# A change to a kernel

A Trainium2 kernel in raw Bass. Each change is traced through the code before it is run; then its result is given, and at the end why.

## The inputs

From the reference program:

~~~python
D_MODEL = 1024
BATCH = 1
SEQ = 128
DEPTH = 2
DEC_BATCH = 1
DEC_SEQ = 256
PAST_LEN = 128
GRID_W = 64
N_EVEN = (DEPTH + 1) // 2
N_ODD = DEPTH // 2
RMS_EPS = 1e-6
NEG_INF = -1e30
SSD_INNER = D_MODEL
SSD_HEADDIM = 64
SSD_HEADS = SSD_INNER // SSD_HEADDIM
SSD_GROUPS = 2
SSD_STATE = 128
SSD_CONV = 5
SSD_CHUNK = 128
SSD_XBC = SSD_INNER + 2 * SSD_GROUPS * SSD_STATE
HY_CH = D_MODEL
HY_ORDER = 2
HY_SHORT = 3
HY_BANDS = 16
HY_FEAT = 1 + 2 * HY_BANDS
HY_HID = 64
HY_MIN_DECAY = abs(math.log(1e-2) / 1.5)
HY_MAX_DECAY = abs(math.log(1e-2) / 0.3)
EVEN_IN = SSD_INNER + SSD_XBC + SSD_HEADS + 3 * HY_CH
EVEN_OUT = SSD_INNER + HY_CH
HEAD_DIM = 64
NA_HEADS = D_MODEL // 128
NA_WIDTH = NA_HEADS * HEAD_DIM
NA_WIN_R = 8
NA_WIN_C = 16
NA_QCB = 16
NA_KCB = NA_QCB + NA_WIN_C
MLA_HEADS = D_MODEL // 128
MLA_Q_RANK = D_MODEL // 4
MLA_KV_RANK = D_MODEL // 8
MLA_NOPE = 64
MLA_ROPE = 32
MLA_V = 64
MLA_QK = MLA_NOPE + MLA_ROPE
ROPE_FREQS = MLA_ROPE // 4
MOE_GROUPS = 4
~~~

The reference program's inputs, by name, type and shape:

~~~text
x_prompt: float32 [1, 128, 1024]
x_sample: float32 [1, 256, 1024]
state_ssd: float32 [1, 1, 2, 16, 64, 128]
cache_na_k: float32 [1, 1, 8, 128, 64]
cache_na_v: float32 [1, 1, 8, 128, 64]
cache_mla_ckv: float32 [1, 1, 128, 128]
cache_mla_krope: float32 [1, 1, 128, 32]
c: float32 [1, 1024]
c_ctx: float32 [1024]
w_ada: float32 [2, 1024, 6144]
b_ada: float32 [2, 6144]
norm_mix: float32 [2, 1024]
norm_ffn: float32 [2, 1024]
norm_final: float32 [1024]
ev_w_in: float32 [1, 1024, 5648]
ev_conv_w: float32 [1, 5, 1536]
ev_conv_b: float32 [1, 1536]
ssd_A_log: float32 [1, 2, 16]
ssd_dt_bias: float32 [1, 2, 16]
ssd_d: float32 [1, 16]
ssd_norm: float32 [1, 1024]
hy_conv_w: float32 [1, 3, 3072]
hy_conv_b: float32 [1, 3072]
hy_w1: float32 [1, 33, 64]
hy_b1: float32 [1, 64]
hy_w2: float32 [1, 64, 64]
hy_b2: float32 [1, 64]
hy_w3: float32 [1, 64, 4096]
hy_freq: float32 [1, 2, 64]
hy_bias: float32 [1, 2, 1024]
ev_w_out: float32 [1, 2048, 1024]
od_w_in: float32 [1, 1024, 1952]
mla_q_norm: float32 [1, 256]
mla_w_uq: float32 [1, 256, 768]
mla_kv_norm: float32 [1, 128]
mla_w_ukv: float32 [1, 128, 1024]
na_rel_bias: float32 [1, 8, 15, 31]
od_w_out: float32 [1, 1024, 1024]
moe_w_gr: float32 [2, 1024, 4]
moe_b_gr: float32 [2, 4]
moe_w_er: float32 [2, 1024, 32]
moe_b_er: float32 [2, 32]
moe_w_gate: float32 [2, 32, 1024, 256]
moe_w_up: float32 [2, 32, 1024, 256]
moe_w_down: float32 [2, 32, 256, 1024]
~~~

## The kernel

This version passes the check below. Parts that the changes do not touch are left out, as marked.

~~~python
from contextlib import ExitStack
import math
import numpy as np
import concourse.bass as bass
from concourse import mybir
F32 = mybir.dt.float32
I32 = mybir.dt.int32
BF16 = mybir.dt.bfloat16
ALU = mybir.AluOpType
ACT = mybir.ActivationFunctionType
AX_X = mybir.AxisListType.X
P = 128
D = 1024
KD = D // P
LP, LS = 128, 256
T = LP + LS
NT = T // P
# ... lines 18 to 24 left out
HY_TAPS, HY_HID, HY_FEAT, HY_BANDS = 3, 64, 33, 16
COL_XBC, COL_DT, COL_HY = D, D + XBC, D + XBC + HEADS
AH, AD = 8, 64
GRID_W, WIN_R, WIN_C = 64, 8, 16
ROPE = 32
QK = AD + ROPE
QR = 256
E, PERG, NG, HID = 32, 8, 4, 256
CAP = 64
AHEAD = 2
# ... lines 35 to 72 left out
def bank_plan():
    j = []
    def job(name, by, block=None, bank=None):
        j.append((name, by, block, bank))
# ... lines 77 to 142 left out
        for t, bank in ((0, 6), (2, 7), (1, 6)):
# ... lines 144 to 187 left out
    def moe(l):
# ... lines 189 to 193 left out
        by_token(1)
        job(("lg", l, 2), "dve")
        by_token(2)
# ... lines 197 to 204 stand in the diff
        job(("lat", c), "act", ("od", 3) if c == 3 else None)
    for c in range(8):
        job(("qk", c), "act", ("od", c // 4) if c % 4 == 3 else None)
# ... lines 208 to 221 left out
    for n in range(-2, len(TURNS) + 1):
# ... lines 223 to 226 left out
            job(("turned", n, 0), "act", None, 4)
            job(("turned", n, 1), "dve", None, 5)
        if n >= 1:
# ... lines 230 to 235 stand in the diff
assert len(JOB) == len(PLAN)
TAKER = [by for _, by, _, _ in PLAN]
RANK = [TAKER[:i].count(TAKER[i]) + 1 for i in range(len(PLAN))]
# ... lines 239 to 241 left out
def bank_order():
    at, held, banks, prior = 7, {}, [], []
    for i, (_, _, _, bank) in enumerate(PLAN):
        if bank is None:
            bank = at = (at + 1) % (ADA_BANK if i < JOB[("ada", 1, 11)] else 8)
# ... lines 247 to 253 left out
ROWS = [[("c_ctx", 8), ("c", 8), ("norm_mix", 16), ("norm_ffn", 16), ("norm_final", 8), ("ssd_norm", 8),
# ... lines 255 to 257 left out
for i, tile in enumerate(ROWS):
    at = 0
    for name, n in tile:
        PAR[name] = i * P + at
        at += n
# ... lines 263 to 265 left out
C_ID, C_GT, C_LE, C_LT, C_GE, C_ONE = (i * P for i in range(6))
# ... lines 267 to 288 left out
        to = [w[:h] for pair in both for w in pair]
# ... lines 290 to 323 left out
def build_kernel(nc, A, K, outs):
    with ExitStack() as ctx:
        sems = {}
        def S(name):
            if name not in sems:
                sems[name] = ctx.enter_context(nc.semaphore(name))
            return sems[name]
# ... lines 331 to 333 left out
        xR = sb("xR", [P, NT, D])
# ... lines 335 to 341 left out
        scr = sb("scr", [P, 624])
# ... lines 343 to 346 left out
        psum = ctx.enter_context(nc.psum_tensor("bank", [P, 8, 512], F32))
        banks = [psum[:, i, :] for i in range(8)]
        gates_d = nc.dram_tensor("gates", (2, 2, 2, D), F32).ap()
        rows_d = [nc.dram_tensor("rows%d" % l, (T, D), F32).ap() for l in range(2)]
        outs_d = [nc.dram_tensor("expert_rows%d" % l, (2 * T, D), F32).ap() for l in range(2)]
        ident = cst[:, C_ID:C_ID + P]
        after, upto = cst[:, C_GT:C_GT + P], cst[:, C_LE:C_LE + P]
        before, since = cst[:, C_LT:C_LT + P], cst[:, C_GE:C_GE + P]
        ones = cst[:, C_ONE:C_ONE + P]
        def area(at, *shape):
            n = int(np.prod(shape))
            assert at + n <= 19744, (at, shape)
            v = ar[:, at:at + n]
            if len(shape) == 2:
                v = v.rearrange("p (a b) -> p a b", a=shape[0])
            if len(shape) == 3:
                v = v.rearrange("p (a b c) -> p a b c", a=shape[0], b=shape[1])
            return v
# ... lines 365 to 374 left out
        nrs = small[:, -3:]
# ... lines 376 to 467 left out
        xs = hview[:, 0:2048].rearrange("p (b n) -> p b n", b=2)
        sg = hview[:, 2048:2560].rearrange("p (b n) -> p b n", b=2)
        hid = hview[:, 2560:3072].rearrange("p (b n) -> p b n", b=2)
        xsT, hidT, ob = area(0, 2, D), area(2048, 2, HID), area(2560, 2, D)
        htok = area(0, NT, D)
        onehots = [area(at, NT, T // 2).bitcast(BF16) for at in (3072, 3968)]
        rmask = area(3648, NT, E)
        rtok = area(3744, 2, NT * E).bitcast(BF16).rearrange("p c (t e x) -> p c t e x", t=NT, x=2)
# ... lines 476 to 483 stand in the diff
        rsc_g, rsc_e = rsc[:, 1000:1012], rsc[:, 1020:1023]
        efirst, thr = small[:, 0:E], small[:, E:E + ROUNDS]
        tokin, tilestart = small[:, E + ROUNDS:E + ROUNDS + 1], small[:, E + ROUNDS + 1:E + ROUNDS + 1 + NT]
        tie = small[:, E + ROUNDS + 1 + NT:E + ROUNDS + 1 + NT + PERG]
        tbli = scr[:, 512:608].bitcast(I32)
        scati = rsc[:, 1100:1196].bitcast(I32)
        idxc = scr[:, 608:612].bitcast(I32)
        ysw = scr[:, 612:618]
# ... lines 492 to 498 left out
        def wide(h):
            return slice(h * 512, (h + 1) * 512)
        done = S("pe_done")
        taken = {x: S(x + "_took") for x in ("act", "dve", "act_first", "dve_first")}
        def full(eng, *name):
            eng.wait_ge(done, JOB[name] + 1)
        def took(eng, *name):
            i = JOB[name]
            if TAKER[i] == "none" and name[0] == "U":
                i += 1
            if TAKER[i] != "none":
                eng.wait_ge(taken[TAKER[i]], RANK[i])
        def bank(*name):
            return banks[BANK[JOB[name]]]
# ... lines 513 to 546 left out
        def expert_full(eng, l, n, s, part):
            if s is None:
                eng.wait_ge(S("afull%d_%d" % (l, part)), 16)
            else:
                m = ring_turn(n)
                eng.wait_ge(S("efull%d_%d" % (l, 3 * s + part)), 16 * ((m - s) // 2 + 1) if isinstance(n, int) else 8 * (m - s) + 16)
# ... lines 553 to 557 left out
        def _(sp):
            for t in range(NT):
                src = A["x_prompt"][0] if t == 0 else A["x_sample"][0, (t - 1) * P:t * P, :]
                sp.dma_start(xR[:, t, :], src).then_inc(S("x_in"), 16)
            def static_load(k, first_after_experts):
                s = k % NSLOT
                if k == len(FIRST) - 1:
                    sp.wait_ge(done, JOB[LAST_SPEC_S] + 1)
                elif k == SSD_NEXT:
                    sp.wait_ge(done, JOB[("y", NT - 1, 3)] + 1)
                elif k >= NSLOT and not first_after_experts:
                    sp.wait_ge(done, LAST_USE[LOADS[k - NSLOT]] + 1)
                sp.dma_start(block_view(LOADS[k]), block_source(LOADS[k])).then_inc(S("full%d" % s), 16)
            def expert_source(l, pair, part):
                name = ("moe_w_gate", "moe_w_up", "moe_w_down")[part]
                src = A[name][l].rearrange("(q e) (p k) n -> q p e (k n)", e=2, p=P)
# ... lines 574 to 576 left out
            def ahead_load(l, part):
                if part == 2:
                    sp.wait_ge(done, JOB[("xn", "ffn%d" % l, NT - 1, 1)] + 1)
                elif l == 0:
                    sp.wait_ge(done, JOB[LAST_UTK if part == 0 else LAST_INV] + 1)
                else:
                    sp.wait_ge(done, JOB[LAST_MIXED] + 1)
                    sp.wait_ge(S("cache_out"), 64)
                sp.dma_start(halves(ahead[part]), expert_source(l, AHEAD, part)).then_inc(S("afull%d_%d" % (l, part)), 16)
            def first_load(l, m, part):
                s = 3 * m + part
                last = max(k for k in range(len(FIRST) if l == 0 else len(LOADS)) if k % NSLOT == s)
                if l == 0 and s == HY_SLOTS[0]:
                    sp.wait_ge(done, JOB[LAST_SPEC_S] + 1)
                elif l == 0 and s == HY_LENT:
                    sp.wait_ge(done, JOB[LAST_INV] + 1)
                elif l == 1 and s >= 3:
                    sp.wait_ge(done, JOB[(("vm", 3), LAST_SCORES_NA, LAST_MIXED)[s - 3]] + 1)
                elif LAST_USE[LOADS[last]] is None:
                    sp.wait_ge(S("wout_used"), LOADS[last][1] + 1)
                else:
                    sp.wait_ge(done, LAST_USE[LOADS[last]] + 1)
                sp.dma_start(halves(expert_part(m, part)), expert_source(l, m, part)).then_inc(S("efull%d_%d" % (l, s)), 16)
            def next_load(l, m, s, pair, parts):
                gone = m - 1 if isinstance(m, int) and m < AHEAD + 2 else m
                for part in parts:
                    sp.wait_ge(S(("g_done%d", "gu_done%d", "down_done%d")[part] % l), gone)
                    sp.dma_start(halves(expert_part(s, part)), expert_source(l, pair, part)).then_inc(S("efull%d_%d" % (l, 3 * s + part)), 16)
            def expert_loads(l):
                if l == 0:
                    ahead_load(l, 0)
                    first_load(l, 1, 0)
                    static_load(n1 - 1, False)
                    first_load(l, 1, 1)
                    ahead_load(l, 1)
                    first_load(l, 1, 2)
                    for part in range(3):
                        first_load(l, 0, part)
                else:
                    first_load(l, 0, 0)
                    for part in range(3):
                        first_load(l, 1, part)
                    for part in range(2):
                        ahead_load(l, part)
                    for part in (1, 2):
                        first_load(l, 0, part)
                ahead_load(l, 2)
                up, down = (0, 1), (2,)
                next_load(l, 2, 0, 3, up)
                next_load(l, 3, 1, 4, up)
                next_load(l, 2, 0, 3, down)
                next_load(l, 3, 1, 4, down)
                next_load(l, 4, 0, 5, up)
                r = trips(sp, l)
                with sp.Fori(2, r - 1) as i:
                    for b in range(2):
                        next_load(l, 2 * i + b + 1, 1 - b, (2 * i + b + 2) % PAIRS, up)
# ... lines 634 to 639 stand in the diff
                    sp.wait_ge(S("rows_in"), 16 * sum(len(t) for t in ROWS))
# ... lines 641 to 653 stand in the diff
            def open_bank(*name):
                i = state["i"]
                assert PLAN[i][0] == name, (PLAN[i][0], name)
                state["i"] += 1
                if PRIOR[i] is not None:
                    took(pe, *PLAN[PRIOR[i]][0])
                return banks[BANK[i]]
            def mm(out, lhsT, rhs, start, stop_):
                return nc.tensor.matmul(out, lhsT, rhs, start=start, stop=stop_, skip_group_check=True)
# ... lines 663 to 673 left out
            def ada(l, b0):
                for b in (b0, b0 + 1):
                    ps = open_bank("adaw", l, b)
                    first = ADA_ENDS[min(e for e in ADA_ENDS if e >= (l, b))]
                    at = 22 - 2 * (b - first)
# ... lines 679 to 682 left out
                    for k in range(KD):
                        g = k % 4
                        last = nc.tensor.matmul(ps[32 * g:32 * g + 32, :], conds[l][:, k, at:at + 32],
# ... lines 686 to 758 left out
            for t in range(NT):
# ... lines 760 to 762 left out
                mm(ps[:, 2 * HEADS:4 * HEADS], ones, dta[:, t, :, :].rearrange("p d h -> p (d h)"), True, True).then_inc(done, 1)
# ... lines 764 to 840 left out
            def tokens(b, o):
                src = u0T if o == 0 else p1T
# ... lines 843 to 1001 left out
            def moe(l):
# ... lines 1003 to 1013 left out
                mm(ps[:, 2 * E:(NT + 1) * E], ones, mask[:, 0:2 * E], False, True).then_inc(done, 1)
# ... lines 1015 to 1032 left out
                def turn(n, b):
                    pe.wait_ge(S("gather%d_%d" % (l, b)), 16 * ((n - b) // 2 + 1) if isinstance(n, int) else 8 * (n - b) + 16)
# ... lines 1035 to 1064 left out
                def down(n, b):
# ... lines 1066 to 1068 left out
                    if not (isinstance(n, int) and n == 0):
                        pe.wait_ge(s["d_act"], n)
                        pe.wait_ge(s["d_dve"], n)
                    w = expert_part(rs, 2).rearrange("p (e k n) -> p e k n", e=2, n=D)
# ... lines 1073 to 1095 left out
                gate_up(n, 1)
                down(n - 1, 0)
                turn_hidden(n, 1)
                down(n, 1)
# ... lines 1100 to 1105 stand in the diff
                m, col = (QK, QR + P - AD) if c == 3 else (P, c * P)
                for k in range(KD):
                    last = mm(bank("lat", c)[0:m, t0 * P:t1 * P], lat_w[:, k, col:col + m], hT[:, k, t0 * P:t1 * P], k == 0, k == KD - 1)
                return last
# ... lines 1110 to 1125 left out
            for c in range(8):
# ... lines 1127 to 1129 left out
                if c == 2:
# ... lines 1131 to 1133 left out
                    mm(ps[:, 0:T], ones, sqkv, True, True).then_inc(done, 1)
# ... lines 1135 to 1235 left out
        def _(act):
            A_ = nc.scalar.activation
            act.dma_start(cst[:, :], K["k_cst"]).then_inc(S("cst_in"), 16)
            for i, tile in enumerate(ROWS):
                at = 0
                for name, n in tile:
                    src = A[name]
                    if len(src.shape) == 1:
                        src = src.rearrange("(r p) -> r p", p=P)
                    elif len(src.shape) == 2:
                        src = src.rearrange("a (r p) -> (a r) p", p=P)
                    else:
                        src = src.rearrange("a b (r p) -> (a b r) p", p=P)
# ... lines 1249 to 1264 left out
            def scale(which, t):
# ... lines 1266 to 1356 left out
            def take_state(d):
# ... lines 1358 to 1364 left out
                if d == 0:
                    for i in range(2):
                        for g in range(2):
                            full(act, "sinit", i, g)
                            A_(sent[:, 3 * i, g * 512:(g + 1) * 512], bank("sinit", i, g)[:, :], ACT.Copy).then_inc(taken["act"], 1)
# ... lines 1370 to 1390 left out
            def take_filters(turn, b, o):
                for s, x, t in HY_FILTERS:
                    full(act, "PQ", b, o, s, x, t)
                    A_(filt(turn, s, x, t), bank("PQ", b, o, s, x, t)[:, :], ACT.Copy).then_inc(taken["act"], 1)
            act.wait_ge(S("const"), 2)
            conditions(1)
            for c in range(3 * KD):
# ... lines 1398 to 1404 left out
                A_(hpad[:, c % 2, 2 + LP:2 + T], ps[:, LP:T], ACT.Copy).then_inc(taken["act"], 1)
                if ("hy", c // KD, c % KD) in F_AFTER:
# ... lines 1407 to 1409 left out
                    src = farg[0:HY_HID, :] if i == 0 else farg
                    A_(dst, src, ACT.Sin).then_inc(S("fsin"), 1)
# ... lines 1412 to 1415 left out
                if (c // KD, c % KD) == GATES_AFTER:
                    for l in range(2):
                        full(act, "gr", l)
                        A_(gstage[0:KD, l, :], bank("gr", l)[0:KD, :], ACT.Copy).then_inc(taken["act"], 1)
# ... lines 1420 to 1424 left out
            for turn, (b, o) in enumerate(HYO):
                for t in (0, 2, 1):
                    full(act, "utk", b, o, t)
                    A_(ut[:, t, :], bank("utk", b, o, t)[:, :], ACT.Copy).then_inc(taken["act"], 1)
# ... lines 1429 to 1433 left out
                A_(him[0], bank("H", b, o, 1)[:, :], ACT.Copy).then_inc(taken["act"], 1)
# ... lines 1435 to 1437 left out
                A_(gsin, bank("G", b, o, 2)[:, :], ACT.Copy).then_inc(taken["act"], 1)
            def moe(l):
# ... lines 1440 to 1454 left out
                for t in range(NT):
                    if t == 1:
                        take_logits(l, 2)
                    for h in range(2):
                        full(act, "htk", l, t, h)
                        A_(htok[:, t, wide(h)], bank("htk", l, t, h)[:, :], ACT.Copy).then_inc(taken["act"], 1)
                    took(act, "htk", l, t, 1)
                    act.dma_start(rows_d[l][cols(t), :], htok[:, t, :]).then_inc(S("rows_out"), 16)
# ... lines 1463 to 1468 left out
                s = {x: S("%s%d" % (x, l)) for x in
                     ("x_ps", "x_act", "x_dve", "gu_done", "silu", "hid", "ht_done", "ht_act", "down_done", "d_act", "d_dve")}
                def take_rows(n, b):
                    act.wait_ge(s["x_ps"], n + 1)
                    A_(xsT[:, b, 0:512], banks[0][:, :], ACT.Copy).then_inc(s["x_act"], 1)
                def take_gate(n, b):
                    act.wait_ge(s["gu_done"], n + 1)
                    if not (isinstance(n, int) and n < 2):
                        act.wait_ge(s["hid"], n - 1)
                    A_(sg[:, b, :], banks[2 + b][:, 0:HID], ACT.Silu).then_inc(s["silu"], 1)
                def take_hidden(n, b):
                    act.wait_ge(s["ht_done"], n + 1)
                    if not (isinstance(n, int) and n < 2):
                        act.wait_ge(s["down_done"], n - 1)
                    A_(hidT[:, b, :], banks[4][:, 0:HID], ACT.Copy).then_inc(s["ht_act"], 1)
                def take_down(n, b, stored):
                    act.wait_ge(s["down_done"], n + 1)
                    act.wait_ge(S("stored%d_%d" % (l, b)), stored)
                    A_(ob[:, b, 0:512], banks[5][:, :], ACT.Copy).then_inc(s["d_act"], 1)
# ... lines 1488 to 1499 left out
                take_gate(n, 1)
                take_down(n - 1, 0, 16 * (r - 1))
                take_hidden(n, 1)
# ... lines 1503 to 1510 stand in the diff
                        squares(t, h)
                weigh(0)
                weigh(1)
                measure(0)
                weigh(2)
                if l == 0:
                    scale("mix1", 0)
                measure(1)
                if l == 0:
                    scale("mix1", 1)
# ... lines 1521 to 1523 left out
            scale("mix1", 2)
            take_scaled("mix1", 1)
            take_scaled("mix1", 2)
            for c in range(4):
                m = QK if c == 3 else P
                full(act, "lat", c)
                A_(latT[0:m, c, :], bank("lat", c)[0:m, 0:T], ACT.Copy).then_inc(taken["act"], 1)
# ... lines 1531 to 1534 left out
            for c in range(8):
                full(act, "qk", c)
                dst = qT[:, c, :] if c < 4 else kT[:, c - 4, 0:T]
                A_(dst, bank("qk", c)[:, 0:T], ACT.Copy).then_inc(taken["act"], 1)
                if c == 2:
                    root("q", QR)
                    full(act, "ss", "kv")
                    A_(rkv, bank("ss", "kv")[:, 0:T], ACT.Sqrt, bias=eps[:, 0:1], scale=1.0 / P).then_inc(taken["act"], 1)
            full(act, "mctx")
            A_(ckvT[:, T:T + P], bank("mctx")[:, 0:P], ACT.Copy)
# ... lines 1545 to 1549 left out
            A_(krto, bank("ckvtok")[:, P:P + QK], ACT.Copy).then_inc(taken["act"], 1)
# ... lines 1551 to 1553 left out
            for h in range(AH):
                full(act, "qm", h)
                A_(qmT[0:QK, h, :], bank("qm", h)[0:QK, 0:T], ACT.Copy).then_inc(taken["act"], 1)
                full(act, "km", h)
                A_(kmT[0:AD, h, :], bank("km", h)[0:AD, :], ACT.Copy).then_inc(taken["act"], 1)
            for t in range(4):
                full(act, "vm", t)
                A_(vm[:, t, :], bank("vm", t)[:, :], ACT.Copy).then_inc(taken["act"], 1)
            for t in range(NT):
                full(act, "v", t)
                A_(vtok[:, t, :], bank("v", t)[:, :], ACT.Copy).then_inc(taken["act"], 1)
            full(act, "ktok")
            A_(ktok, bank("ktok")[:, :], ACT.Copy).then_inc(taken["act"], 1)
            full(act, "kctx")
            A_(kT[:, :, T:T + P], bank("kctx")[:, :].rearrange("p (c n) -> p c n", c=4), ACT.Copy).then_inc(taken["act"], 1)
# ... lines 1569 to 1571 left out
            def exps(n):
                kind, i, g = TURNS[n]
                b, w = n % 3, (1 if i == "p" else 3) * P
                scale = (AD if kind == "na" else QK) ** -0.5
# ... lines 1576 to 1581 left out
            def take_turned(n):
# ... lines 1583 to 1586 left out
                A_(probT[n % 2][:, 0, 0:w], bank("turned", n, 0)[:, 0:w], ACT.Copy).then_inc(taken["act"], 1)
            def take_mixed(n):
# ... lines 1589 to 1591 left out
                A_(oT[:, (0 if kind == "na" else 4) + g, q0:q0 + P], bank("mixed", n)[:, 0:P], ACT.Copy).then_inc(taken["act"], 1)
# ... lines 1593 to 1600 left out
            for t in range(NT):
                dst = outs[0][0] if t == 0 else outs[1][0, (t - 1) * P:t * P, :]
                for h in range(2):
                    act.wait_ge(S("fin%d" % t), h + 1)
                    act.dma_start(dst[:, wide(h)], xR[:, t, wide(h)]).then_inc(S("y_out"), 16)
# ... lines 1606 to 1608 left out
        def _(dve):
            TT, TS, STT = nc.vector.tensor_tensor, nc.vector.tensor_scalar, nc.vector.scalar_tensor_tensor
# ... lines 1611 to 1615 left out
            def take(ins):
                ins.then_inc(taken["dve"], 1)
# ... lines 1618 to 1621 left out
            def ada(l, b0):
                if (l, b0 + 1) in ADA_ENDS:
# ... lines 1624 to 1628 left out
                    take(TT(mod[:, l, 4 * first:4 * (first + n), :].rearrange("p (b m) v -> p b m v", m=4), sums,
# ... lines 1630 to 1634 left out
            def gain(i, l, name, chunk0, last_block):
                took(dve, "ada", l, last_block)
                g = par[:, PAR[name] + l * KD:PAR[name] + (l + 1) * KD]
                STT(out=gmod[:, i, :, :], in0=mod[:, l, chunk0:chunk0 + KD, :], scalar=1.0, in1=over(g, 2),
                    op0=add, op1=mult).then_inc(S("gain"), 1)
                dve.wait_ge(S("gain"), i + 1)
            def root(which, t):
                i = NORMS.index(which)
                dve.wait_ge(S("xrt"), NT * i + t + 1)
                nc.vector.reciprocal(nrs[:, t:t + 1], nrs[:, t:t + 1]).then_inc(S("xrs"), 1)
                dve.wait_ge(S("xrs"), NT * i + t + 1)
                if which != "final":
                    TS(xn[which][:, t, 512:D], xR[:, t, 512:D], nrs[:, t:t + 1], None, mult).then_inc(S("xn1"), 1)
# ... lines 1648 to 1652 left out
                    last = TS(hT[:, 4 + c, cols(t)], bank("xn", which, t, 1)[:, cols(c)], gmod[:, i, 4 + c, v:v + 1],
                              mod[:, l, chunk0 + 4 + c, v:v + 1], mult, add)
                last.then_inc(taken["dve_first" if i == 0 else "dve"], 1)
            def add_gated(name, l, t, h):
# ... lines 1657 to 1663 stand in the diff
            nc.vector.memset(conds[0], 0.0)
            nc.vector.memset(cpad, 0.0).then_inc(S("const"), 1)
            dve.wait_ge(S("d2_in"), 16)
# ... lines 1667 to 1683 left out
            take(last)
            took(dve, "dt")
            STT(out=dtw[:, 1, :], in0=dtw[:, 0, :], scalar=-1.0, in1=dtw[:, 0, :], op0=mult, op1=ALU.min).then_inc(S("dt_abs"), 1)
# ... lines 1687 to 1693 left out
            link(STT(out=dts.rearrange("p d t h -> p (d t h)"), in0=dtw[:, 0, :], scalar=0.0, in1=dtw[:, 5, :], op0=ALU.max, op1=add))
            for d in range(2):
                last = STT(out=dta[:, :, d, :], in0=dts[:, d, :, :], scalar=-1.0, in1=over(arow[:, d, :], NT, False), op0=mult, op1=mult)
            last.then_inc(S("dta"), 1)
            n = T + PAD
            for c in range(KX):
# ... lines 1700 to 1702 left out
                src, acc = cpad[:, c % 2, :], cacc[:, c % 2, 0:n]
# ... lines 1704 to 1721 left out
            def enter_state(d):
                src, dst, t = ((0, 1, 1), (3, 2, 2))[d]
# ... lines 1724 to 1774 left out
            for k in range(KD):
                STT(out=szT[:, k, :], in0=szT[:, k, :], scalar=col("ssd_norm", k), in1=rstd, op0=mult, op1=mult).then_inc(S("yn"), 1)
# ... lines 1777 to 1796 left out
            for c in range(3 * KD):
                q, k = divmod(c, KD)
                took(dve, "hy", q, k)
                src, acc = hpad[:, c % 2, :], hacc[:, c % 2, 0:n]
# ... lines 1801 to 1842 left out
            def spectrum(turn, b, o, s, k):
# ... lines 1844 to 1851 left out
                y0, y1 = yspec[i][:, 0, :], yspec[i][:, 1, :]
# ... lines 1853 to 1889 left out
            def moe(l):
# ... lines 1891 to 1968 left out
                take(RED(tb, bank("tbl", l)[:, 0:192].rearrange("p (r x) -> p r x", x=2), AX_X, add))
# ... lines 1970 to 1972 left out
                link(STT(out=sf, in0=tb, scalar=-1.0, in1=empty, op0=add, op1=add))
                TT(tbli, sf, second, add).then_inc(S("table"), 1)
                COPY(scati, sf).then_inc(S("stores"), 1)
                r = trips(dve, l)
                s = {x: S("%s%d" % (x, l)) for x in
                     ("x_ps", "x_act", "x_dve", "gu_done", "silu", "hid", "ht_done", "ht_act", "down_done", "d_act", "d_dve")}
# ... lines 1979 to 1981 left out
                def take_up(n, b):
                    dve.wait_ge(s["silu"], n + 1)
                    if not (isinstance(n, int) and n < 2):
                        dve.wait_ge(s["ht_done"], n - 1)
                    TT(hid[:, b, :], sg[:, b, :], banks[2 + b][:, HID:2 * HID], mult).then_inc(s["hid"], 1)
                def take_down(n, b, stored):
                    dve.wait_ge(s["down_done"], n + 1)
                    dve.wait_ge(S("stored%d_%d" % (l, b)), stored)
                    COPY(ob[:, b, 512:1024], banks[6][:, :]).then_inc(s["d_dve"], 1)
# ... lines 1991 to 1999 left out
                n = 2 * r - 1
                take_up(n, 1)
                take_down(n - 1, 0, 16 * (r - 1))
# ... lines 2003 to 2016 stand in the diff
                root(after_moe, 0)
                combine(2)
                root(after_moe, 1)
            def top_scores(n):
                kind, i, g = TURNS[n]
                b, w = n % 3, (1 if i == "p" else 3) * P
                scale = (AD if kind == "na" else QK) ** -0.5
# ... lines 2024 to 2029 left out
                TS(nrows[:, b, 1, :], nrows[:, b, 0, :], -scale, None, mult).then_inc(S("negm"), 1)
# ... lines 2031 to 2038 left out
            def take_turned(n):
# ... lines 2040 to 2043 left out
                take(COPY(probT[n % 2][:, 1, 0:w], bank("turned", n, 1)[:, 0:w]))
# ... lines 2045 to 2060 left out
            for k in range(2):
                STT(out=latT[:, k, :], in0=latT[:, k, :], scalar=col("mla_q_norm", k), in1=rstd, op0=mult, op1=mult).then_inc(S("qn"), 1)
            took(dve, "ss", "kv")
            link(nc.vector.reciprocal(rkv, rkv))
            STT(out=ckvT[:, 0:T], in0=latT[:, 2, :], scalar=col("mla_kv_norm", 0), in1=rkv, op0=mult, op1=mult).then_inc(S("ckvn"), 1)
# ... lines 2066 to 2076 left out
            for n in range(-2, len(TURNS)):
                if n >= 0:
                    normalise(n)
                if n + 2 < len(TURNS):
                    top_scores(n + 2)
# ... lines 2082 to 2093 stand in the diff
            dma = pool.dma_start
            dma(small[:, 0:-4], K["k_small"]).then_inc(S("small_in"), 16)
            dma(pick, K["k_pick"]).then_inc(S("small_in"), 16)
            with nc.allow_non_contiguous_dma(reason="a few small parameters"):
                dma(d2[0:KD, :], A["ssd_d"][0].rearrange("(c h) -> c h", h=2)).then_inc(S("d2_in"), 16)
            dma(wdtt, A["ev_w_in"][0, :, COL_DT:COL_DT + HEADS].rearrange("(k p) n -> p k n", p=P)).then_inc(S("dtin"), 16)
            dma(brow, A["ssd_dt_bias"][0].partition_broadcast(P)).then_inc(S("dtin"), 16)
            dma(arow, A["ssd_A_log"][0].partition_broadcast(P)).then_inc(S("dtin"), 16)
            full(pool, "par", 4)
            for d in range(2):
                dma(stok[d], A["state_ssd"][0, 0, d].rearrange("(c h) q n -> (h q) c n", h=2)).then_inc(S("sinit_in%d" % d), 16)
            pool.wait_ge(S("dta"), 1)
            pool.wait_ge(S("xbc"), KX)
            for n, (t, q) in enumerate(QUADS):
# ... lines 2108 to 2111 left out
                nc.gpsimd.tensor_tensor(m2, cbb[:, q // 2, :].unsqueeze(1).to_broadcast([P, 4, P]),
                                        dts[:, 1, t, hs].unsqueeze(2).to_broadcast([P, 4, P]), ALU.mult)\
                    .then_inc(S("m2"), 1)
            full(pool, "y", 2, 3)
            with nc.allow_non_contiguous_dma(reason="a few small parameters"):
                dma(dft, K["k_dft"]).then_inc(S("hyc_in"), 16)
                dma(w1t[0:HY_FEAT, :], A["hy_w1"][0]).then_inc(S("hyc_in"), 16)
                dma(featt[0:HY_FEAT, :], K["k_feat"]).then_inc(S("hyc_in"), 16)
                for j in range(2):
                    dma(w2t[0:HY_HID, j * HY_HID:(j + 1) * HY_HID], A["hy_w2"][0]).then_inc(S("hyc_in"), 16)
                for src, c, n in ((A["hy_b1"][0], 0, 1), (A["hy_freq"][0, 0], 1, 1), (A["hy_b2"][0], 2, 2), (A["hy_freq"][0, 1], 3, 2)):
                    for j in range(n):
                        dma(fpar[j * HY_HID:(j + 1) * HY_HID, c:c + 1], src.rearrange("(p o) -> p o", o=1)).then_inc(S("hyc_in"), 16)
            w3 = A["hy_w3"][0].rearrange("a (o d n) -> a d o n", o=2, d=2)
            for which, (block, b) in enumerate(((LOADS[HY_PARAMS[0]], 0), (LOADS[HY_PARAMS[1]], 1))):
                pool.wait_ge(done, LAST_USE[block] + 1)
                if which == 0:
                    dma(flip, K["k_flip"]).then_inc(S("hypar0_in"), 16)
                    for j in range(2):
                        for o in range(2):
                            dma(w3s[j * HY_HID:(j + 1) * HY_HID, :, o, :], w3[:, j, o, :].rearrange("a (b n) -> a b n", b=2))\
                                .then_inc(S("hypar0_in"), 16)
                else:
                    for o in range(2):
                        dma(hyb[:, :, o, :], A["hy_bias"][0, o].rearrange("(b n) -> b n", b=2).partition_broadcast(P))\
                            .then_inc(S("hypar1_in"), 16)
                dma(decay[b], K["k_decay"][:, :, b * 512:(b + 1) * 512].rearrange("t p n -> p t n")).then_inc(S("hypar%d_in" % which), 16)
            pool.wait_ge(S("hypar0_in"), 16 * 6)
            for turn, (b, o) in enumerate(HYO):
                if turn == 1:
                    pool.wait_ge(S("hypar1_in"), 16 * 3)
                for s, x, t in HY_FILTERS:
                    took(pool, "PQ", b, o, s, x, t)
                    at = filt(turn, s, x, t)
                    nc.gpsimd.tensor_tensor(at, at, decay[b][:, s + t, :], ALU.mult).then_inc(S("pq"), 1)
            def moe(l):
                took(pool, *(LAST_INV if l == 0 else LAST_MIXED))
                def gate_row(v):
                    dma(grow, gates_d[l, 0, v].partition_broadcast(P)).then_inc(S("gates_in"), 16)
# ... lines 2151 to 2155 left out
                dma(wr[:, :, 0:NG], A["moe_w_gr"][l].rearrange("(k p) n -> p k n", p=P)).then_inc(sem, 16)
                dma(wr[:, :, NG:NG + E], A["moe_w_er"][l].rearrange("(k p) n -> p k n", p=P)).then_inc(sem, 16)
                dma(rbias[:, 0:NG], A["moe_b_gr"][l].partition_broadcast(P)).then_inc(sem, 16)
                dma(rbias[:, NG:NG + E], A["moe_b_er"][l].partition_broadcast(P)).then_inc(sem, 16)
                dma(slotrow, K["k_slots"]).then_inc(sem, 16)
                took(pool, ("wout", "odout")[l], 0, 1)
                gate_row(1)
                full(pool, "htk", l, NT - 1, 1)
                nc.gpsimd.memset(xs, 0.0).then_inc(S("xs0"), 1)
                pool.wait_ge(S("xs0"), l + 1)
                def gather(n, b):
# ... lines 2167 to 2188 stand in the diff
                for n in range(4):
                    gather(n, n % 2)
                r = trips(pool, l)
                with pool.Fori(0, r - 2) as i:
                    for b in range(2):
# ... lines 2194 to 2212 stand in the diff
            dma(vctok.rearrange("p (h c) -> p h c", h=AH), A["cache_na_v"][0, 0].rearrange("h t c -> t h c")).then_inc(S("nactx_in"), 16)
            dma(nmask, K["k_mask"].rearrange("i p n -> p i n")).then_inc(S("nactx_in"), 16)
            dma(rope[AD:QK, :, :], K["k_rope"]).then_inc(S("nactx_in"), 16)
            dma(rev, K["k_rev"]).then_inc(S("nactx_in"), 16)
            nc.gpsimd.memset(kr96[:, 0:AD], 0.0).then_inc(S("kr0"), 1)
            dma(ckctok, A["cache_mla_ckv"][0, 0]).then_inc(S("mctx_in"), 16)
            dma(kr96[:, AD:QK], A["cache_mla_krope"][0, 0]).then_inc(S("mctx_in"), 16)
            full(pool, "lat", 3)
            dma(wuq, A["mla_w_uq"][0].rearrange("(k p) n -> p k n", p=P)).then_inc(S("wmla_in"), 16)
            dma(wukv, A["mla_w_ukv"][0]).then_inc(S("wmla_in"), 16)
            def bias_load(i, h):
                tab = A["na_rel_bias"]
                for pr_ in range(2):
                    base = h * 465 + (6 - 2 * i + pr_) * 31 - (GRID_W - WIN_C)
                    src = bass.AP(tab.tensor, base, [[1, GRID_W], [31, LS // GRID_W], [1, GRID_W]])
                    dst = nbias[pr_ * GRID_W:(pr_ + 1) * GRID_W, i, h, :].rearrange("p (a c) -> p a c", a=LS // GRID_W)
                    dma(dst, src).then_inc(S("nbias"), 16)
# ... lines 2230 to 2234 left out
            for i in range(2):
                pool.wait_ge(S("nbias"), 16 * 2 * AH * 2)
                nc.gpsimd.tensor_tensor(nbias[:, i], nbias[:, i], nmask[:, i, :].unsqueeze(1).to_broadcast([P, AH, LS]), ALU.add)\
                    .then_inc(S("nmasked"), 1)
            moe(1)
_INS = ['x_prompt', 'x_sample', 'state_ssd', 'cache_na_k', 'cache_na_v', 'cache_mla_ckv', 'cache_mla_krope', 'c', 'c_ctx',
        'w_ada', 'b_ada', 'norm_mix', 'norm_ffn', 'norm_final', 'ev_w_in', 'ev_conv_w', 'ev_conv_b', 'ssd_A_log',
# ... lines 2242 to 2244 left out
_OUTS = [(1, LP, D), (1, LS, D), (1, 1, 2, HEADS, HDIM, STATE), (1, 1, AH, LP, AD), (1, 1, AH, LP, AD),
# ... lines 2246 to 2266 left out
~~~

## The check

Each version is built for the chip and then run in the instruction-level simulator with its race detector on. The run must end, and the outputs must be finite and agree with the reference within bounds. A version can fail by a data race, a semaphore race, a deadlock, NaN or inf, wrong values, a read of memory that it has not written, or a refusal by the build. The simulator fills memory that was never written with NaN and refuses most reads of bytes that still belong to an earlier tile. The race detector takes semaphore waits and drains, with what follows from them, as order. Queue order serves between TensorE's matmuls and transposes, except in the row-tile case below; on another engine it does not order a compute instruction's write after an earlier compute instruction's read, whatever the distance. It also counts as data races, when nothing orders them, two engines on one PSUM bank and 32-partition quadrant, reads included; two matmuls from different row tiles of one tiling mode into one bank and quadrant; and two Pool instructions in which different Q7 cores both read or both write the same 16 partitions, the cores being counted from each operand's start partition. A wait on an engine's compute instruction covers its earlier compute instructions. Most reads of SBUF or PSUM bytes last written under another tensor's name are refused, padding included.

## Change 1, to the kernel above

~~~diff
--- before.py
+++ after.py
@@ -197,8 +197,13 @@
         job(("pos", l), "dve")
         job(("tbl", l), "dve")
         job(("MOE", l), "none")
+    def spread(l):
+        for v in range(2):
+            for h in range(2):
+                job(("gff", l, v, h), "dve", None, (0, 1, 6, 7)[2 * v + h])
     outward("wout", "ffn0", 0)
     moe(0)
+    spread(0)
     for t in range(NT):
         scaled("mix1", t)
     for c in range(4):
@@ -230,6 +235,9 @@
             job(("mixed", n - 1), "act", None, 6 + (n - 1) % 2)
     outward("odout", "ffn1", 1)
     moe(1)
+    spread(1)
+    for h in range(2):
+        job(("gfin", h), "dve", None, 4 + h)
     return j
 PLAN = bank_plan()
 JOB = {n: i for i, (n, _, _, _) in enumerate(PLAN)}
@@ -476,8 +484,7 @@
         rsc = area(4608, 1500)
         ahead = [area(6144 + SLOT * i, SLOT) for i in range(3)]
         yg = [area(6144 + 2048 * t, 2, D) for t in range(NT)]
-        gff = area(12288, 2, D)
-        gfin = area(14336, D)
+        gff_row, gfin_row = area(12288, 2, D)[0:1, :, :], area(14336, D)[0:1, :]
         wr = area(19456, KD, NG + E)
         slotrow = scr[:, 0:T]
         rbias = scr[:, T:T + NG + E]
@@ -634,6 +641,14 @@
                         next_load(l, 2 * i + b, b, (2 * i + b + 1) % PAIRS, down)
                 next_load(l, 2 * r - 2, 0, PAIRS - 1, down)
                 return r
+            def row_loads(l, r):
+                for b in range(2):
+                    sp.wait_ge(S("stored%d_%d" % (l, b)), 16 * r)
+                src = outs_d[l].rearrange("(c t p) n -> t p c n", c=2, p=P)
+                for h in range(2):
+                    sp.dma_start(yg[0][:, :, wide(h)], src[0][:, :, wide(h)]).then_inc(S("yg0%d" % h), 16)
+                for t in range(1, NT):
+                    sp.dma_start(yg[t], src[t]).then_inc(S("yg%d" % t), 16)
             n1 = len(FIRST)
             for k in range(n1 - 1):
                 if k == 1:
@@ -641,13 +656,15 @@
                     sp.wait_ge(S("small_in"), 16 * 2)
                 static_load(k, False)
             r = expert_loads(0)
+            row_loads(0, r)
             for k in range(n1, len(LOADS)):
                 s = k % NSLOT
                 gone = 2 * r - (1 if s >= 3 else 0)
                 sp.wait_ge(S("down_done0") if s % 3 == 2 else S("gu_done0"), gone)
                 sp.wait_ge(S("yg%d" % (NT - 1)), 16)
                 static_load(k, True)
-            expert_loads(1)
+            r = expert_loads(1)
+            row_loads(1, r)
         @block.tensor
         def _(pe):
             state = {"i": 0}
@@ -1100,6 +1117,16 @@
                 for x in ("x_act", "x_dve", "ht_act", "d_act", "d_dve", "hid"):
                     pe.wait_ge(s[x], 2 * r)
                 pe.sem_inc(done, 1)
+                pe.wait_ge(S("gff_in"), 16 * (l + 1))
+                for v in range(2):
+                    for h in range(2):
+                        ps = open_bank("gff", l, v, h)
+                        mm(ps[:, :], ones[0:1, :], gff_row[:, v, wide(h)], True, True).then_inc(done, 1)
+                if l == 1:
+                    pe.wait_ge(S("gfin_in"), 16)
+                    for h in range(2):
+                        ps = open_bank("gfin", h)
+                        mm(ps[:, :], ones[0:1, :], gfin_row[:, wide(h)], True, True).then_inc(done, 1)
             moe(0)
             lat_w = block_view(("od", 3))
             def latent(c, t0, t1):
@@ -1503,8 +1530,9 @@
                 take_down(n, 1, 16 * (r - 1))
                 A_(spare, eps[:, 0:1], ACT.Sqrt)
                 def weigh(t):
-                    act.wait_ge(S("yg%d" % t), 16 * (l + 1))
-                    A_(yg[t][:, 0, :], yg[t][:, 0, :], ACT.Copy, scale=ysw[:, t:t + 1]).then_inc(S("y0"), 1)
+                    for h in range(2):
+                        act.wait_ge(S("yg0%d" % h if t == 0 else "yg%d" % t), 16 * (l + 1))
+                        A_(yg[t][:, 0, wide(h)], yg[t][:, 0, wide(h)], ACT.Copy, scale=ysw[:, t:t + 1]).then_inc(S("y0"), 1)
                 def measure(t):
                     for h in range(2):
                         act.wait_ge(S("xup"), 2 * NT * l + 2 * t + h + 1)
@@ -1657,7 +1685,7 @@
                 full(dve, name, t, h)
                 ps = bank(name, t, h)
                 if h == 0 and t < 2:
-                    dve.wait_ge(S("gates_in"), 64 * l + 16 * (t + 1))
+                    dve.wait_ge(S("gates_in"), 32 * l + 16 * (t + 1))
                 link(TT(ps[:, :], ps[:, :], grow[:, wide(h)], mult))
                 take(TT(xR[:, t, wide(h)], xR[:, t, wide(h)], ps[:, :], add))
             nc.vector.memset(eps[:, :], EPS)
@@ -2003,14 +2031,19 @@
                 take_down(n, 1, 16 * (r - 1))
                 def combine(t):
                     v = min(t, 1)
-                    dve.wait_ge(S("y0"), NT * l + t + 1)
-                    if t == 0:
-                        dve.wait_ge(S("gates_in"), 64 * (l + 1))
-                    link(STT(out=yg[t][:, 0, :], in0=yg[t][:, 1, :], scalar=ysw[:, NT + t:NT + t + 1], in1=yg[t][:, 0, :],
-                             op0=mult, op1=add))
-                    link(TT(yg[t][:, 0, :], yg[t][:, 0, :], gff[:, v, :], mult))
                     for h in range(2):
-                        TT(xR[:, t, wide(h)], xR[:, t, wide(h)], yg[t][:, 0, wide(h)], add).then_inc(S("xup"), 1)
+                        y0, y1 = yg[t][:, 0, wide(h)], yg[t][:, 1, wide(h)]
+                        dve.wait_ge(S("y0"), 2 * NT * l + 2 * t + h + 1)
+                        link(STT(out=y0, in0=y1, scalar=ysw[:, NT + t:NT + t + 1], in1=y0, op0=mult, op1=add))
+                        if t < 2:
+                            full(dve, "gff", l, v, h)
+                        weighed = TT(y0, y0, bank("gff", l, v, h), mult)
+                        if t != 1:
+                            take(weighed)
+                            took(dve, "gff", l, v, h)
+                        else:
+                            link(weighed)
+                        TT(xR[:, t, wide(h)], xR[:, t, wide(h)], y0, add).then_inc(S("xup"), 1)
                 after_moe = ("mix1", "final")[l]
                 combine(0)
                 combine(1)
@@ -2082,12 +2115,13 @@
                 if n >= 0:
                     take_turned(n)
             moe(1)
-            dve.wait_ge(S("gfin_in"), 16)
             for t in range(NT):
                 if t == 2:
                     root("final", t)
                 for h in range(2):
-                    STT(out=xR[:, t, wide(h)], in0=xR[:, t, wide(h)], scalar=nrs[:, t:t + 1], in1=gfin[:, wide(h)], op0=mult, op1=mult)\
+                    if t == 0:
+                        full(dve, "gfin", h)
+                    STT(out=xR[:, t, wide(h)], in0=xR[:, t, wide(h)], scalar=nrs[:, t:t + 1], in1=bank("gfin", h), op0=mult, op1=mult)\
                         .then_inc(S("fin%d" % t), 1)
         @block.gpsimd
         def _(pool):
@@ -2167,22 +2201,26 @@
                     if not (isinstance(n, int) and n < 2):
                         pool.wait_ge(S("x_ps%d" % l), n - 1)
                     pool.wait_ge(S("table"), l + 1)
-                    at = tbli[:, n:n + 1] if isinstance(n, int) else tbli[:, bass.ds(n, 1)]
-                    need = pool.to_reg(n + 1)
-                    nc.gpsimd.tensor_copy(idxc[:, b:b + 1], at).then_inc(S("idx%d" % l), 1)
-                    pool.wait_ge(S("rows_out"), 16 * NT * (l + 1))
-                    pool.wait_ge(S("idx%d" % l), need)
-                    nc.gpsimd.indirect_dma_start(xs[:, b, :], None, rows_d[l], bass.IndirectOffsetOnAxis(ap=idxc[:, b:b + 1], axis=0),
+                    if isinstance(n, int):
+                        at = tbli[:, n:n + 1]
+                        pool.wait_ge(S("rows_out"), 16 * NT * (l + 1))
+                    else:
+                        at = idxc[:, b:b + 1]
+                        need = pool.to_reg(n - 3)
+                        nc.gpsimd.tensor_copy(at, tbli[:, bass.ds(n, 1)]).then_inc(S("idx%d" % l), 1)
+                        pool.wait_ge(S("rows_out"), 16 * NT * (l + 1))
+                        pool.wait_ge(S("idx%d" % l), need)
+                    nc.gpsimd.indirect_dma_start(xs[:, b, :], None, rows_d[l], bass.IndirectOffsetOnAxis(ap=at, axis=0),
                                                  bounds_check=T - 1, oob_is_err=False)\
                         .then_inc(S("gather%d_%d" % (l, b)), 16)
                 def scatter(n, b):
-                    for who in ("d_act", "d_dve"):
-                        pool.wait_ge(S("%s%d" % (who, l)), n + 1)
                     pool.wait_ge(S("stores"), l + 1)
                     need = pool.to_reg(n + 1)
                     nc.gpsimd.tensor_copy(idxc[:, 2 + b:3 + b], scati[:, bass.ds(n, 1)]).then_inc(S("sidx%d" % l), 1)
                     pool.wait_ge(S("rows_out"), 16 * NT * (l + 1))
                     pool.wait_ge(S("sidx%d" % l), need)
+                    for who in ("d_act", "d_dve"):
+                        pool.wait_ge(S("%s%d" % (who, l)), need)
                     nc.gpsimd.indirect_dma_start(outs_d[l], bass.IndirectOffsetOnAxis(ap=idxc[:, 2 + b:3 + b], axis=0), ob[:, b, :], None,
                                                  bounds_check=2 * T - 1, oob_is_err=False)\
                         .then_inc(S("stored%d_%d" % (l, b)), 16)
@@ -2194,19 +2232,11 @@
                         scatter(2 * i + b, b)
                         gather(2 * i + b + 4, b)
                 pool.wait_ge(S("down_done%d" % l), AHEAD + 1)
-                for v in range(2):
-                    dma(gff[:, v, :], gates_d[l, 1, v].partition_broadcast(P)).then_inc(S("gates_in"), 16)
+                dma(gff_row, gates_d[l, 1].unsqueeze(0)).then_inc(S("gff_in"), 16)
                 if l == 1:
-                    dma(gfin, A["norm_final"].partition_broadcast(P)).then_inc(S("gfin_in"), 16)
+                    dma(gfin_row, A["norm_final"].unsqueeze(0)).then_inc(S("gfin_in"), 16)
                 for n in range(4):
                     scatter(2 * r - 4 + n, n % 2)
-                need = pool.to_reg(16 * r)
-                pool.wait_ge(S("table"), l + 1)
-                for b in range(2):
-                    pool.wait_ge(S("stored%d_%d" % (l, b)), need)
-                src = outs_d[l].rearrange("(c t p) n -> t p c n", c=2, p=P)
-                for t in range(NT):
-                    dma(yg[t], src[t]).then_inc(S("yg%d" % t), 16)
             moe(0)
             pool.wait_ge(S("xup"), 2 * NT)
             dma(kctok.rearrange("p (h c) -> p h c", h=AH), A["cache_na_k"][0, 0].rearrange("h t c -> t h c")).then_inc(S("nactx_in"), 16)
~~~

### Trace

1. Hunks in order.
- Plan: four `gff` jobs after each `MOE` (banks 0, 1, 6, 7, taker dve), and two `gfin` jobs (banks 4, 5) at the end.
- Areas: `gff`/`gfin` become one-partition rows at 12288 and 14336.
- SP: `row_loads` waits on `stored` and loads `yg`, with semaphores `yg00`, `yg01`, `yg1`, `yg2`. It is called for both layers.
- PE: K=1 matmuls of `ones[0:1, :]` by the rows, after `gff_in`/`gfin_in`.
- Act: `weigh` works in halves, so `y0` counts two per tile.
- DVE: `gates_in` is 32 per layer, `combine` works in halves from PSUM, and the final STT reads PSUM.
- Pool: static gathers index through `tbli`, and dynamic ones use `idx` from 1. `scatter` copies its index before the `d_act`/`d_dve` waits. The row DMAs are new, and the `stored` waits and `yg` DMAs are gone.

2. Plan against PE order. The plan has `MOE`, then `gff` (0,0), (0,1), (1,0), (1,1), then `mix1`. PE does `pe.sem_inc(done, 1)` for MOE, then opens `gff` in the same v, h order. In layer 1, `gfin` 0 and 1 follow. Each matmul increments `done` once, so `JOB + 1` holds. Where `state["i"]` steps over `MOE` is left out; the next `open_bank` already needed that step.

3. Banks. Are 0, 1, 6, 7 free? PE waits for `x_act`, `x_dve`, `ht_act`, `d_act`, `d_dve`, `hid` at 2r. The printed takes read banks 0, 2+b, 4, 5, 6 and are covered. Earlier users come through `PRIOR` or were taken before the expert loop. Banks 4 and 5 for `gfin` are released by `ht_act` and `d_act`. A bank is reused by `mix1` only after `took` of its `gff` job.

4. Ranks. The DVE take order must be (0,0), (0,1), (1,0), (1,1). `combine(0)` takes v=0, h=0 and 1. `combine(1)` uses `link` and takes nothing. `root(after_moe, 0)` increments `xrs` and, in layer 0, `xn1`, not `taken`. `combine(2)` takes v=1, h=0 and 1. No other take is printed between them, and the `mix1` takes come later. The ranks match, and bank 6 or 7 is not released before tile 2 has read it. `gfin` is never taken, but nothing opens a bank after it.

5. Could PE, waiting for `combine(2)` to free bank 6 or 7, stop the chain? `combine(2)` needs `weigh(2)`. Act issues that after `measure(0)`, which waits for `xup` of tile 0. `scale("mix1", 0)` comes after `weigh(2)`. `root(…, 0)` on DVE needs `measure(0)` only. Nothing in that path needs a `mix1` matmul, so there is no cycle.

6. Operands. `ones[0:1, :]` is [1,128] and the moving row [1,512], both from partition 0, giving a full fp32 bank. Each gate times 1.0 lands on all 128 partitions. `gates_d[l, 1].unsqueeze(0)` is [1,2,1024], matching `gff_row`, and `norm_final` gives [1,1024]. `TT(y0, y0, bank)` and the final STT have one PSUM tensor each. The Trainium skill's PSUM page allows VectorE one tensor input from PSUM, so both are legal.

7. Memory under the rows. They lie in the old `gff`/`gfin` areas, partition 0 only, so nothing new is covered. The DMA still follows `down_done` >= AHEAD+1 = 3, when pair 2 has been read. In layer 0, PE's row reads end before DVE's `full`, hence before `xup`, which Pool awaits. `yg` spans 6144 to 12288 and misses both rows. The wait for `gff_in` (16, then 32) meets one DMA per layer.

8. `gates_in`. `gate_row(0)` and `gate_row(1)` give 16 and 32 in layer 0, and 48 and 64 in layer 1. `32 * l + 16 * (t + 1)` asks 16, 32, 48, 64. The removed `64 * (l + 1)` wait belonged to gff.

9. `row_loads`. Each parity receives r scatters, so 16r is the final value. Both parities are awaited before the first read of `outs_d`. The slices on both sides are [P,2,512]. `weigh(0)` h=0 waits `yg00`, h=1 `yg01`. DVE's read of `yg[t][:, 1]` is ordered through Act's `y0`. Those scatters need no load that SP holds back, since the last `next_load` is already issued. Static loads still wait for `yg2`.

10. `y0`. Act emits t=0, 1, 2 with h=0, 1, for counts 1 to 6. DVE waits for 2t+h+1, plus 6 in layer 1. `xup` keeps six increments per layer, as `measure` and Pool expect. The product is ordered before the add by `took` or `link`.

11. Gathers. n = 0..3 read `tbli` directly after the `table` wait. In the loop n = 2i+b+4, so need = 1, 2, 3 and so on, matching copies now made only there. At n=6 the copy overwrites `idxc[:, 0]` used by gather 4. `x_ps` >= 5 means turn 4 has run, so that gather has landed.

12. Scatter. Before, `d_act` >= n+1 stood in front of the copy into `idxc[:, 2+b]`. `take_down(n)` waits for the store of n-2, so the old offset column was free. Now the copy comes first. At n=2 it overwrites column 2, named by scatter 0. Does anything order that? Scatter 1 waits for `d_act` >= 2, and `take_down(1)` awaits nothing of scatter 0. The four final scatters have no gathers between them, so completion of n-2 is not implied.

13. What remains is the Pool side. Scatter n-1 executes `pool.wait_ge(S("sidx%d" % l), need)` on its own copy, which was issued after scatter n-2. A wait on an engine's compute instruction covers its earlier compute instructions. The Trainium skill's DMA page says that Q7 cores compute a GpSimd DMA's descriptors, so the index read belongs to the Pool instruction and ends before scatter n's copy. If the offset read were instead held until the transfer completes, this would be a data race. The payload `ob` is still guarded by `d_act`/`d_dve` at n+1 before the DMA.

14. End of Pool's `moe(0)`. The dropped `stored` waits guarded `outs_d`, now guarded on SP. Pool's next work waits for `xup` >= 6, which follows Act, the `yg` DMAs and `stored`. Reuse of `ob` and `scr` is thereby ordered.

15. Weighing. Counts, ranks, banks and operands close. The riskiest access is the early copy into `idxc[:, 2+b]`. It is closed by the `sidx` wait of the scatter between, provided the offsets are read as part of the Pool instruction. The forecast is a pass, with a data race on that column as the main alternative.

Verdict before the run: it passes the check (chance of passing: 60 in 100).

### Result

The version failed with a data race.

~~~text
RaceCondition: Single-core race (core 0)
WRITE(scr) without proper synchronization with prior op READ(scr) that updates stored0_0 to 16, but this WRITE only waited on stored0_0 >= 0.
Prior Instruction I-7792 :  PL DMACopy out=[dt.float32@expert_rows0_set:[[1024, 768], [1, 1024]]] in=[dt.float32@arena_set+2560:[[19744, 128], [1, 1024]], dt.int32@scr_set+610:[[624, 128], [1, 1]], R[Pool_val_767_7790]] queue=qPoolDynamic mode=Copy oob_is_err=False cce_op=AluOpType.bypass single_packet=False ant_dge_precooked=False  update:S[stored0_0]+=16
Current Instruction I-7779 :  PL TensorCopy out=[dt.int32@scr_set+610:[[624, 128], [1, 1]]] in=[dt.int32@arena_set:R[Pool_tmp_7784][[19744, 128], [1, 1]]]  update:S[sidx0]++1
~~~

## Trying a fix

Step 12 found it; step 13 wrongly dismissed it. I-7779 is `scatter`'s copy into `scr` column 610, `idxc[:, 2]`; I-7792 is the earlier scatter reading that column until `stored0_0` reaches 16. `sidx` covers copies, not DMA completion. Waiting directly on scatter n-2's store keeps the copy early.

~~~diff
--- before.py
+++ after.py
@@ -2217,4 +2217,5 @@
                     pool.wait_ge(S("stores"), l + 1)
                     need = pool.to_reg(n + 1)
+                    pool.wait_ge(S("stored%d_%d" % (l, b)), 8 * (n - b))
                     nc.gpsimd.tensor_copy(idxc[:, 2 + b:3 + b], scati[:, bass.ds(n, 1)]).then_inc(S("sidx%d" % l), 1)
                     pool.wait_ge(S("rows_out"), 16 * NT * (l + 1))
~~~

Before scatter n there are (n - b) / 2 scatters of its parity, so `8 * (n - b)` counts exactly their increments: 0, 16, 32, and 16r - 16 at the last. `take_down` already needs that store, so no new cycle arises. Gather columns stay ordered through `x_ps`. The risks are the extra register expression on Pool and a fault in the new row loads or PSUM gates that the first one hid; a pass is more likely. Chance of passing: 77 in 100.

The patched version passed the check.

The run confirms that waiting for the store of scatter n-2 before the index copy removes the race; nothing else then fails the check, and the patched version was not run on a chip. The patch cures the fault. It keeps the moved `d_act`/`d_dve` waits and gives up only a copy that runs before that store, which `take_down` needs anyway. Only the last calls of `take_down`, with `16 * (r - 1)`, are printed; that the calls in the loop wait for the store of n-2 in the same way rests on lines left out. The gathers' dynamic copy needs no mending: `x_ps` guards it.

## Why change 1 failed

The check decides: outside TensorE, queue order does not put a compute instruction's write after an earlier read by a compute instruction or a DMA, and the offset read of the DMA counts until its `stored` increment. Before the change, `d_act` >= n+1 stood before the copy, and `take_down` gives that increment only after its own `stored` wait. Harm on a chip was not tested and is unclear: it depends on when the offsets have been read.

The trace in hindsight. Step 12 rightly found that `d_act` >= 2 in scatter 1 does not order the copy at n = 2 after scatter 0. Step 13 closed the question with the `sidx` wait of the scatter between, which shows only that a copy is complete. That Q7 cores compute the descriptors does not, in this check, end the offset read before the next copy. Step 13 also named the alternative, a read held until the transfer completes; step 15 repeated the closure and ranked that alternative second.

Step 12 singled out the four final scatters for having no gathers between them. The gathers in the loop do not help either: `gather(4, 0)` and `gather(5, 1)` wait for `x_ps` >= 3 and 4, which says nothing of a store.

Step 11 used the sound test for gathers, that the transfer has landed. Applied to `scatter`, it would have shown the missing `stored` wait, which is what the patched version adds.

To carry over. When a wait moves below a copy that refills the offset column of an indirect DMA, check that something before the copy still implies the earlier DMA's completion semaphore; a wait on a later Pool compute instruction does not count for it in this check. The same holds for any other bytes that a DMA reads and a compute instruction then overwrites.
